# A change to a kernel

A Trainium2 kernel in Tile. Each change is traced through the code before it is run; then its result is given, and at the end why.

## The inputs

From the reference program:

~~~python
D_MODEL = 1024
BATCH = 1
SEQ = 2048
DEPTH = 1
MIX_WIDTH = D_MODEL
CONV_WIDTH = MIX_WIDTH // 2
SGU_WIDTH = MIX_WIDTH - CONV_WIDTH
HEAD_DIM = 64
CONV_HEADS = CONV_WIDTH // HEAD_DIM
SGU_HEADS = SGU_WIDTH // HEAD_DIM
CONV_K = 3
CHUNK = 128
IN_COLS = 3 * CONV_WIDTH + 2 * SGU_WIDTH
D_FF = ((8 * D_MODEL // 3 + 255) // 256) * 256
N_MOD = 6
EPS = 1e-6
kernel_name = "hybrid_shortconv_chunked_sgu_adaln"
_first_inputs = setup_inputs
_narrow_inputs = setup_inputs
_drawn_inputs = setup_inputs
def setup_inputs(seed: int = 0) -> dict:
    key = jax.random.key(seed)
    ks = jax.random.split(key, 20)
    f32 = jnp.float32
    nrm = lambda k, shape, scale: jax.random.normal(k, shape, f32) * scale
    gain = lambda k, shape: 1.0 + 0.02 * jax.random.normal(k, shape, f32)
    return {
        "x": nrm(ks[0], (BATCH, SEQ, D_MODEL), 1.0),
        "c": nrm(ks[1], (BATCH, D_MODEL), 1.0),
        "w_mod": nrm(ks[2], (DEPTH, D_MODEL, N_MOD * D_MODEL), D_MODEL ** -0.5),
        "b_mod": nrm(ks[3], (DEPTH, N_MOD * D_MODEL), 0.01),
        "norm_mix": gain(ks[4], (DEPTH, D_MODEL)),
        "w_in": nrm(ks[5], (DEPTH, D_MODEL, IN_COLS), D_MODEL ** -0.5),
        "conv_w": nrm(ks[6], (DEPTH, CONV_K, CONV_WIDTH), CONV_K ** -0.5),
        "v_norm": gain(ks[7], (DEPTH, SGU_WIDTH)),
        "w_s": nrm(ks[8], (DEPTH, SGU_HEADS, CHUNK, CHUNK), CHUNK ** -0.5),
        "b_s": gain(ks[9], (DEPTH, SGU_HEADS, CHUNK)),
        "out_norm_a": gain(ks[10], (DEPTH, CONV_WIDTH)),
        "out_norm_b": gain(ks[11], (DEPTH, SGU_WIDTH)),
        "w_out": nrm(ks[12], (DEPTH, MIX_WIDTH, D_MODEL), MIX_WIDTH ** -0.5),
        "norm_ffn": gain(ks[13], (DEPTH, D_MODEL)),
        "w_up": nrm(ks[14], (DEPTH, D_MODEL, 2 * D_FF), D_MODEL ** -0.5),
        "w_down": nrm(ks[15], (DEPTH, D_FF, D_MODEL), D_FF ** -0.5),
        "norm_final": gain(ks[16], (D_MODEL,)),
    }
def setup_inputs(seed=0):
    import zlib
    import numpy as np
    out = dict(_first_inputs(seed))
    spreads = {}
    factors = {'b_mod': 3.433,
     'norm_mix': 3.884,
     'v_norm': 8.0,
     'b_s': 8.0,
     'out_norm_a': 7.032,
     'out_norm_b': 7.067,
     'norm_ffn': 4.388,
     'norm_final': 2.906}
    for name, (base, spread) in spreads.items():
        noise = np.random.default_rng([zlib.crc32(name.encode()), seed]).standard_normal(out[name].shape)
        drawn = base * np.exp(spread * noise) if base else spread * noise
        out[name] = __import__('jax').numpy.asarray(drawn.astype(out[name].dtype))
    for name, factor in factors.items():
        out[name] = (out[name] * factor).astype(out[name].dtype)
    return out
def setup_inputs(seed=0):
    out = dict(_narrow_inputs(seed))
    wider = {'v_norm': 6.12, 'b_s': 4.27, 'out_norm_a': 3.33, 'out_norm_b': 3.36, 'norm_final': 3.24}
    for name, times in wider.items():
        mean = out[name].mean()
        out[name] = (mean + times * (out[name] - mean)).astype(out[name].dtype)
    return out
def setup_inputs(seed=0):
    import zlib
    import numpy as np
    out = dict(_drawn_inputs(seed))
    spreads = {}
    factors = {}
    for name, (base, spread) in spreads.items():
        noise = np.random.default_rng([zlib.crc32(name.encode()), seed]).standard_normal(out[name].shape)
        drawn = base * np.exp(spread * noise) if base else spread * noise
        out[name] = __import__('jax').numpy.asarray(drawn.astype(out[name].dtype))
    for name, factor in factors.items():
        out[name] = (out[name] * factor).astype(out[name].dtype)
    return out
~~~

## The kernel

This version passes the check below.

~~~python
from contextlib import ExitStack
import concourse.bass as bass
import concourse.tile as tile
from concourse import mybir
from concourse.masks import make_identity
from concourse._compat import with_exitstack
F32 = mybir.dt.float32
F32R = mybir.dt.float32r
AF = mybir.ActivationFunctionType
ALU = mybir.AluOpType
P = 128
S = 2048
D = 1024
CW = 512
FF = 2816
HD = 64
NH = 8
Q = 512
NQ = S // Q
NB = 2
QB = NQ // NB
KT = D // P
CT = CW // P
NJ = FF // P
EPS = 1e-6
HS = 0.375 ** 0.2
V_NMIX, V_NFFN, V_NFIN, V_ONA, V_ONB, V_CW, V_BMOD, V_BS = 0, 8, 16, 24, 28, 32, 44, 92
NVEC = 100
U_CONV, U_V, U_U, U_OUT, U_FF = 0, 12, 16, 20, 28
NU = U_FF + 3 * NJ
@with_exitstack
def trunk_kernel(
    ctx: ExitStack,
    tc: tile.TileContext,
    xT: bass.AP,
    crow: bass.AP,
    wpair: bass.AP,
    wmodT: bass.AP,
    vecs: bass.AP,
    vnorm: bass.AP,
    wsT: bass.AP,
    wts: bass.AP,
    outT: bass.AP,
):
    nc = tc.nc
    const = ctx.enter_context(tc.tile_pool(name="const", bufs=1))
    pool = ctx.enter_context(tc.tile_pool(name="pool", bufs=1))
    psum = ctx.enter_context(tc.tile_pool(name="psum", bufs=8, space=bass.MemoryType.PSUM))
    def ps_tile(name):
        return psum.tile([P, Q], F32, tag="ps", name=name)
    def hi_lo_tile(name):
        return pool.tile([P, 2, Q], F32R, tag="hT", name=name, bufs=16)
    def quad(tag, name, bufs, dt=F32):
        return pool.tile([P, 4, Q], dt, tag=tag, name=name, bufs=bufs)
    def tmp(name):
        return pool.tile([P, Q], F32, tag="t", name=name, bufs=6)
    cb = const.tile([P, D], F32, name="cb")
    vec = const.tile([P, NVEC], F32, name="vec")
    ones_d = const.tile([P, P], F32, name="ones_d")
    nc.vector.memset(ones_d, 1.0 / D)
    ones_c = const.tile([P, P], F32, name="ones_c")
    nc.vector.memset(ones_c, 1.0 / CW)
    eps_t = const.tile([P, 1], F32, name="eps_t")
    nc.vector.memset(eps_t, EPS * HS ** -2)
    ident = const.tile([P, P], F32, name="ident")
    make_identity(nc, ident)
    def vcol(i):
        return vec[:, i:i + 1]
    def rsqrt_into(r, ms, n):
        nc.scalar.activation(r, ms, AF.Abs_reciprocal_sqrt, bias=eps_t, scale=HS ** -2)
        y = tmp("y")[:, :n]
        a = tmp("a")[:, :n]
        nc.vector.tensor_mul(y, r, r)
        nc.vector.scalar_tensor_tensor(out=y, in0=ms, scalar=EPS, in1=y, op0=ALU.add, op1=ALU.mult)
        nc.vector.scalar_tensor_tensor(
            out=a, in0=y, scalar=-10.0 / 3.0 * HS ** 2, in1=y, op0=ALU.add, op1=ALU.mult
        )
        nc.vector.scalar_tensor_tensor(out=r, in0=a, scalar=5.0 * HS ** 4, in1=r, op0=ALU.add, op1=ALU.mult)
    def square_into(acc, src, first, add=None):
        if first:
            nc.scalar.activation(acc, src, AF.Square)
        else:
            sq = tmp("sq")[:, :src.shape[-1]]
            nc.scalar.activation(sq, src, AF.Square)
            (add or nc.vector).tensor_add(acc, acc, sq)
    def acc_tile(name):
        return pool.tile([P, Q], F32, tag="acc", name=name, bufs=3)
    def rms_rows(sums, ones, name, ms=None):
        n = sums[0].shape[-1]
        ms = (ms or ps_tile(f"ms_{name}"))[:, :n]
        for k, s in enumerate(sums):
            nc.tensor.matmul(ms, ones, s, start=k == 0, stop=k == len(sums) - 1)
        return rms_finish(ms, n, name)
    def rms_finish(ms, n, name):
        r = pool.tile([P, Q], F32, tag="R", name=f"R_{name}", bufs=2)[:, :n]
        rsqrt_into(r, ms, n)
        return r
    def split(dst, src, sub=None):
        nc.scalar.copy(dst[:, 0, :], src)
        (sub or nc.vector).tensor_sub(dst[:, 1, :], src, dst[:, 0, :].bitcast(F32))
    def weight_tile(name):
        return pool.tile([P, 2, 1024], F32R, tag="w", name=f"w_{name}", bufs=5)
    def weight(u, name, sub=None):
        raw = pool.tile([P, 1024], F32, tag="raw", name=f"raw_{name}", bufs=3)
        nc.sync.dma_start(raw, wts[u])
        w = weight_tile(name)
        split(w, raw, sub)
        return w
    def mm3(ps, l_hi, l_lo, r_hi, r_lo, start, stop):
        nc.tensor.matmul(ps, l_hi, r_hi, start=start, stop=False)
        nc.tensor.matmul(ps, l_hi, r_lo, start=False, stop=False)
        nc.tensor.matmul(ps, l_lo, r_hi, start=False, stop=stop)
    mod = const.tile([P, 48], F32, name="mod")
    gain = const.tile([P, 2, KT], F32, name="gain")
    def modulation(t, w):
        nc.vector.scalar_tensor_tensor(
            out=w, in0=w, scalar=1.0, in1=cb, op0=ALU.mult, op1=ALU.mult, accum_out=mod[:, t:t + 1]
        )
        nc.vector.tensor_add(mod[:, t:t + 1], mod[:, t:t + 1], vcol(V_BMOD + t))
    def gains(i, g0, kt):
        nc.vector.scalar_tensor_tensor(
            out=gain[:, i, kt:kt + 1], in0=mod[:, 24 * i + 8 + kt:24 * i + 9 + kt], scalar=1.0,
            in1=vcol(g0 + kt), op0=ALU.add, op1=ALU.mult,
        )
    todo = list(range(16, 48))
    def more_modulation(n):
        for _ in range(min(n, len(todo))):
            t = todo.pop(0)
            raw = pool.tile([P, 1024], F32, tag="raw", name=f"wm_{t}", bufs=3)
            nc.sync.dma_start(raw, wmodT[t - 16])
            modulation(t, raw)
            if 32 <= t < 40:
                gains(1, V_NFFN, t - 32)
    def scaled(dst, src, r, i, kt):
        nc.vector.scalar_tensor_tensor(
            out=dst, in0=src, scalar=gain[:, i, kt:kt + 1], in1=r, op0=ALU.mult, op1=ALU.mult
        )
    def shifted(u, i, kt, name):
        sh = mod[:, 24 * i + kt:24 * i + kt + 1]
        h = hi_lo_tile(f"h_{name}")
        nc.scalar.activation(h[:, 0, :], u, AF.Identity, bias=sh)
        nc.vector.scalar_tensor_tensor(
            out=h[:, 1, :], in0=u, scalar=sh, in1=h[:, 0, :].bitcast(F32), op0=ALU.add, op1=ALU.subtract
        )
        return h
    def modulated(src, r, i, kt, name):
        u = tmp(f"u_{name}")
        scaled(u, src, r, i, kt)
        return shifted(u, i, kt, name)
    def load_x_tile(q, kt):
        xt = pool.tile([P, Q], F32, tag="xin", name=f"xin_{q}_{kt}", bufs=8)
        nc.sync.dma_start(xt, xT[q, :, kt, :])
        return xt
    def load_x(q):
        return [load_x_tile(q, kt) for kt in range(KT)]
    def x_squares(q, xs, add=None):
        acc = acc_tile(f"sx_{q}")
        for kt in range(KT):
            square_into(acc, xs[kt], kt == 0, add)
        return acc
    halo = const.tile([P, CT, 2], F32, name="halo")
    nc.vector.memset(halo, 0.0)
    ws_sb = const.tile([P, NH, P], F32, name="ws_sb")
    vn_b = const.tile([P, CW], F32, name="vn_b")
    def sgu_consts():
        nc.sync.dma_start(ws_sb, wsT)
        nc.gpsimd.affine_select(
            out=ws_sb, in_=ws_sb, compare_op=ALU.is_ge, fill=0.0, base=0,
            pattern=[[0, NH], [1, P]], channel_multiplier=-1,
        )
        nc.sync.dma_start(vn_b, vnorm.partition_broadcast(P))
    def project(ps, w, hq, sl=slice(0, Q)):
        for kt in range(KT):
            ksl = slice(kt * P, kt * P + P)
            mm3(ps, w[:, 0, ksl], w[:, 1, ksl], hq[kt][:, 0, sl], hq[kt][:, 1, sl], kt == 0, kt == KT - 1)
    class Conv:
        def __init__(self, b):
            self.b = b
            self.ya = None
        def gate(self, ct, i, cg, hc, bg):
            b = self.b
            if self.ya is None:
                self.ya = [quad("x1", f"ya_{b}_{k}", 4) for k in range(QB)]
                self.acc = [acc_tile(f"sa_{b}_{k}") for k in range(QB)]
            cgs = tmp(f"cg_{b}_{ct}_{i}")
            nc.scalar.copy(cgs, cg)
            z = pool.tile([P, Q + 2], F32, tag="xin", name=f"z_{b}_{ct}_{i}", bufs=8)
            nc.vector.tensor_copy(z[:, 0:2], halo[:, ct, :])
            nc.vector.tensor_mul(z[:, 2:], hc, cgs)
            nc.vector.tensor_copy(halo[:, ct, :], z[:, Q:Q + 2])
            t = tmp(f"cv_{b}_{ct}_{i}")
            nc.scalar.mul(t, z[:, 0:Q], vcol(V_CW + ct))
            for k in (1, 2):
                nc.vector.scalar_tensor_tensor(
                    out=t, in0=z[:, k:k + Q], scalar=vcol(V_CW + 4 * k + ct), in1=t,
                    op0=ALU.mult, op1=ALU.add,
                )
            y = self.ya[i][:, ct, :]
            nc.vector.tensor_mul(y, bg, t)
            square_into(self.acc[i], y, ct == 0)
        def normalise(self, i):
            r = rms_rows([self.acc[i]], ones_c, f"a{self.b}_{i}")
            for ct in range(CT):
                nc.vector.tensor_mul(self.ya[i][:, ct, :], self.ya[i][:, ct, :], r)
        def split(self, i):
            return [scaled_split(self.ya[i][:, ct, :], vcol(V_ONA + ct), f"ya_{self.b}_{i}_{ct}")
                    for ct in range(CT)]
        def unit(self, u, sub=None):
            return weight(U_CONV + u, f"c{self.b}_{u}", sub)
        def first(self, n):
            m = n - n % 3
            return [(u, i) for us in (range(m), range(m, n)) for i in range(QB) for u in us]
        def ps(self, u, i):
            return ps_tile(f"c{self.b}_{u}_{i}")
        def rest(self, u0, pss, hT, extra):
            for u in range(u0, 3 * CT):
                w = self.unit(u)
                row = []
                for i in range(QB):
                    ps = self.ps(u, i)
                    project(ps, w, hT[i])
                    row.append(ps)
                pss.append(row)
                extra()
                if u % 3 == 2:
                    for i in range(QB):
                        self.gate(u // 3, i, *[row[i] for row in pss])
                    pss = []
    def scaled_split(src, col, name):
        h = hi_lo_tile(name)
        nc.scalar.mul(h[:, 0, :], src, col)
        nc.vector.scalar_tensor_tensor(
            out=h[:, 1, :], in0=src, scalar=col, in1=h[:, 0, :].bitcast(F32), op0=ALU.mult, op1=ALU.subtract
        )
        return h
    def token_rms(t, name):
        n = Q // P
        ms = pool.tile([P, n], F32, tag="ms", name=f"ms_{name}", bufs=2)
        for c in range(n):
            sq = tmp(f"sq_{name}")
            nc.scalar.activation(sq, t[:, c, :], AF.Square, accum_out=ms[:, c:c + 1])
        nc.vector.tensor_scalar_mul(ms, ms, 1.0 / CW)
        r = pool.tile([P, n], F32, tag="rt", name=f"rt_{name}", bufs=2)
        rsqrt_into(r, ms, n)
        return r
    def token_major(hq, ws, out, name, after=lambda c: None):
        for c in range(Q // P):
            ps = ps_tile(f"{name}_{c}")
            csl = slice(c * P, c * P + P)
            for kt in range(KT):
                h, w = hq[kt], ws[kt // 2]
                ksl = slice((kt % 2) * CW, (kt % 2) * CW + CW)
                mm3(ps, h[:, 0, csl], h[:, 1, csl], w[:, 0, ksl], w[:, 1, ksl], kt == 0, kt == KT - 1)
            nc.scalar.activation(out[:, c, :], ps, AF.Gelu_apprx_tanh)
            after(c)
    def spatial_gate(u, vn, name):
        pss = []
        for hp in range(NH // 2):
            ps = ps_tile(f"mx_{name}_{hp}").rearrange("p (h c d) -> p h c d", h=2, d=HD)
            for k in range(2):
                h = 2 * hp + k
                dsl = slice(h * HD, h * HD + HD)
                nc.tensor.matmul(ps[:, k], ws_sb[:, h, :], vn[:, :, dsl], start=True, stop=True)
            for k in range(2):
                h = 2 * hp + k
                dsl = slice(h * HD, h * HD + HD)
                nc.vector.scalar_tensor_tensor(
                    out=u[:, :, dsl], in0=ps[:, k], scalar=vcol(V_BS + h), in1=u[:, :, dsl],
                    op0=ALU.add, op1=ALU.mult,
                )
        r = token_rms(u, f"y_{name}")
        for c in range(Q // P):
            nc.vector.tensor_scalar_mul(u[:, c, :], u[:, c, :], r[:, c:c + 1])
    def channel_major(y, name):
        out = []
        for ct in range(CT):
            ps = ps_tile(f"tr_{name}_{ct}")
            for c in range(Q // P):
                csl = slice(c * P, c * P + P)
                nc.tensor.transpose(ps[:, csl], y[:, c, ct * P:ct * P + P], ident)
            out.append(scaled_split(ps, vcol(V_ONB + ct), f"yb_{name}_{ct}"))
        return out
    def mixer(b, hT, conv):
        wv = [weight(U_V + k, f"v{b}_{k}") for k in range(4)]
        vn = []
        for i in range(QB):
            v = quad("x1", f"v_{b}_{i}", 4)
            def after(c):
                if i == 0 and c in (1, 2):
                    conv.normalise(c - 1)
                if i == 0:
                    more_modulation(2)
            token_major(hT[i], wv, v, f"v{b}_{i}", after)
            r = token_rms(v, f"v{b}_{i}")
            for c in range(Q // P):
                nc.vector.scalar_tensor_tensor(
                    out=v[:, c, :], in0=v[:, c, :], scalar=r[:, c:c + 1], in1=vn_b, op0=ALU.mult, op1=ALU.mult
                )
            vn.append(v)
        more_modulation(len(todo))
        wu = [weight(U_U + k, f"u{b}_{k}") for k in range(4)]
        us = [quad("g", f"u_{b}_{i}", 3) for i in range(QB)]
        y = []
        token_major(hT[0], wu, us[0], f"u{b}_0")
        spatial_gate(us[0], vn[0], f"{b}_0")
        y.append(conv.split(0))
        def after(c):
            if c == 2:
                y[0] += channel_major(us[0], f"{b}_0")
        token_major(hT[1], wu, us[1], f"u{b}_1", after)
        spatial_gate(us[1], vn[1], f"{b}_1")
        y.append(conv.split(1))
        return y, lambda: channel_major(us[1], f"{b}_1")
    def out_proj(b, y, late):
        xq = [[quad("x1", f"x1_{b}_{i}_{k}", 4) for k in range(2)] for i in range(QB)]
        for k in range(2):
            for i in range(QB):
                nc.sync.dma_start(xq[i][k], xT[b * QB + i, :, 4 * k:4 * k + 4, :])
        nxt["xq"] = xq
        x1 = [[xq[i][dt // 4][:, dt % 4, :] for dt in range(KT)] for i in range(QB)]
        acc = [acc_tile(f"s1_{b}_{i}") for i in range(QB)]
        h2 = [[], []]
        for grp in range(2):
            ws = [weight(U_OUT + 4 * grp + k, f"o{b}_{grp}_{k}") for k in range(4)]
            for i in range(QB):
                for k in range(4):
                    dt = 4 * grp + k
                    ps = ps_tile(f"o{b}_{i}_{dt}")
                    project(ps, ws[k], y[i])
                    x = x1[i][dt]
                    nc.vector.scalar_tensor_tensor(
                        out=x, in0=ps, scalar=mod[:, 16 + dt:17 + dt], in1=x, op0=ALU.mult, op1=ALU.add
                    )
                    square_into(acc[i], x, dt == 0)
                    if (grp, i, k) == (0, 0, 1):
                        y[1] += late()
                    if (grp, i) == (1, 1):
                        if k == 0:
                            r = rms_rows([acc[0]], ones_d, f"1{b}_0")
                        for kt in ((), (0, 1, 2), (3, 4, 5), (6, 7))[k]:
                            h2[0].append(modulated(x1[0][kt], r, 1, kt, f"2_{b}_0_{kt}"))
        def second():
            r = rms_rows([acc[1]], ones_d, f"1{b}_1")
            return lambda: [modulated(x1[1][kt], r, 1, kt, f"2_{b}_1_{kt}") for kt in range(KT)]
        return x1, h2, second
    class Up:
        def __init__(self, b, j):
            self.b, self.j = b, j
            self.w = [weight(U_FF + 3 * j + k, f"gu{b}_{j}_{k}") for k in range(2)]
            self.g = quad("g", f"g_{b}_{j}", 3, F32R)
        def run(self, i, h, mid=lambda: None, sl=slice(0, Q)):
            pss = []
            for k in range(2):
                ps = ps_tile(f"gu{self.b}_{self.j}_{i}_{k}")[:, sl]
                project(ps, self.w[k], h, sl=sl)
                pss.append(ps)
                if k == 0:
                    mid()
            s = tmp(f"s_{self.b}_{self.j}_{i}")[:, sl]
            nc.scalar.activation(s, pss[0], AF.Silu)
            nc.vector.tensor_mul(s, pss[1], s)
            split(self.g[:, 2 * i:2 * i + 2, sl], s)
    class Down:
        def __init__(self, b, ups, x1):
            self.b, self.ups, self.x1 = b, ups, x1
            self.w = [weight(U_FF + 3 * u.j + 2, f"d{b}_{u.j}") for u in ups]
        def run(self, i, lead=0, after=lambda dt: None, sl=slice(0, Q)):
            n = len(self.ups)
            pss = {}
            def part(dt, k):
                if k == 0:
                    pss[dt] = ps_tile(f"d{self.b}_{self.ups[0].j}_{i}_{dt}")[:, sl]
                dsl = slice(dt * P, dt * P + P)
                w, g = self.w[k], self.ups[k].g
                mm3(pss[dt], w[:, 0, dsl], w[:, 1, dsl], g[:, 2 * i, sl], g[:, 2 * i + 1, sl],
                    k == 0, k == n - 1)
            for dt in range(lead):
                part(dt, 0)
            for dt in range(KT):
                for k in range(1 if dt < lead else 0, n):
                    part(dt, k)
                x = self.x1[i][dt][:, sl]
                nc.vector.scalar_tensor_tensor(
                    out=x, in0=pss[dt], scalar=mod[:, 40 + dt:41 + dt], in1=x, op0=ALU.mult, op1=ALU.add
                )
                after(dt)
    def final(x, dt, r):
        nc.vector.scalar_tensor_tensor(
            out=x, in0=x, scalar=vcol(V_NFIN + dt), in1=r, op0=ALU.mult, op1=ALU.mult
        )
    def store(b, i, xq, dt, n, sl=slice(0, Q)):
        d0 = dt + 1 - n
        nc.sync.dma_start(outT[b * QB + i, :, d0:dt + 1, sl], xq[i][d0 // 4][:, d0 % 4:d0 % 4 + n, sl])
    def ffn(b, x1, h2, second, early, last):
        ups = [Up(b, 0), Up(b, 1)]
        later = []
        ups[0].run(0, h2[0], mid=lambda: later.append(second()))
        h2[1] = later[0]()
        ups[1].run(0, h2[0])
        ups[0].run(1, h2[1])
        ups[1].run(1, h2[1])
        for j in range(2, NJ, 2):
            nxt = Up(b, j)
            for i in range(QB):
                nxt.run(i, h2[i])
                early(j, i)
            down = Down(b, ups, x1)
            for i in range(QB):
                down.run(i)
            ups = [nxt, Up(b, j + 1)]
            if j + 2 < NJ:
                for i in range(QB):
                    ups[1].run(i, h2[i])
        last(ups, Down(b, ups, x1))
    def start():
        n = 4
        ms = [ps_tile(f"ms_x{q}") for q in range(QB)]
        conv = Conv(0)
        pss = [[None] * QB for _ in range(n)]
        for u, i in conv.first(n):
            pss[u][i] = conv.ps(u, i)
        xs = [load_x(0), None]
        nc.sync.dma_start(cb, crow.partition_broadcast(P))
        nc.sync.dma_start(vec, vecs)
        for kt in range(KT):
            sq = tmp(f"sq0_{kt}")
            nc.scalar.activation(sq, xs[0][kt], AF.Square)
            nc.tensor.matmul(ms[0], ones_d, sq, start=kt == 0, stop=kt == KT - 1)
        nc.scalar.activation(cb, cb, AF.Silu)
        hT = [[], []]
        r = [None, None]
        ws = [weight_tile(f"c0_k{k}") for k in range(KT // 2)]
        def load(kt):
            pair = pool.tile([P, 2, D], F32, tag="x1", name=f"wp_{kt}", bufs=4)
            nc.sync.dma_start(pair, wpair[kt])
            raw = pool.tile([P, 1024], F32, tag="raw", name=f"raw_c0_k{kt}", bufs=3)[:, :n * P]
            nc.sync.dma_start(
                raw.rearrange("p (u c) -> p u c", u=n),
                wts[U_CONV:U_CONV + n, :, kt * P:kt * P + P].rearrange("u p c -> p u c"),
            )
            if kt == 2:
                xs[1] = []
                for k in range(2):
                    half = quad("g", f"x_1_{k}", 3)
                    nc.sync.dma_start(half, xT[1, :, 4 * k:4 * k + 4, :])
                    xs[1] += [half[:, t, :] for t in range(4)]
            modulation(kt, pair[:, 0, :])
            modulation(8 + kt, pair[:, 1, :])
            gains(0, V_NMIX, kt)
            split(ws[kt // 2][:, :, (kt % 2) * n * P:(kt % 2 + 1) * n * P], raw, nc.gpsimd)
        def step(i, kt):
            hT[i].append(modulated(xs[i][kt], r[i], 0, kt, f"1_{i}_{kt}"))
            h, w = hT[i][kt], ws[kt // 2]
            for u in range(n):
                o = (kt % 2 * n + u) * P
                mm3(pss[u][i], w[:, 0, o:o + P], w[:, 1, o:o + P], h[:, 0, :], h[:, 1, :],
                    kt == 0, kt == KT - 1)
        for kt in range(KT):
            load(kt)
            if kt == 0:
                r[0] = rms_finish(ms[0], Q, "x0")
            step(0, kt)
            if kt == 3:
                acc = x_squares(1, xs[1], nc.gpsimd)
            if kt == 4:
                nc.tensor.matmul(ms[1], ones_d, acc, start=True, stop=True)
                r[1] = rms_finish(ms[1], Q, "x1")
            if kt >= 5:
                step(1, 2 * (kt - 5))
                step(1, 2 * (kt - 5) + 1)
        step(1, 6)
        step(1, 7)
        sgu_consts()
        for i in range(QB):
            conv.gate(0, i, *[pss[u][i] for u in range(3)])
        conv.rest(n, pss[3:], hT, lambda: more_modulation(3))
        return hT, conv
    nxt = {}
    def early(j, i):
        q = QB
        if j + 6 == NJ and i == 0:
            xs = load_x(q)
            nxt["x"] = [xs]
            nxt["acc"] = x_squares(q, xs)
        if j + 4 == NJ and i == 0:
            r = rms_rows([nxt["acc"]], ones_d, f"x{q}")
            for kt in range(KT):
                scaled(nxt["x"][0][kt], nxt["x"][0][kt], r, 0, kt)
            nxt["h"] = [[], []]
    def transition(ups, down):
        b = 0
        x1, xq, h2, h = down.x1, nxt["xq"], nxt["h2"], nxt["h"]
        acc = [acc_tile(f"s2_{b}_{i}") for i in range(QB)]
        ups[1].run(0, h2[0])
        xs = []
        def after(dt):
            square_into(acc[0], x1[0][dt], dt == 0, nc.gpsimd)
            h[0].append(shifted(nxt["x"][0][dt], 0, dt, f"1_{QB}_{dt}"))
            xs.append(load_x_tile(QB + 1, dt))
        down.run(0, 4, after)
        ups[1].run(1, h2[1])
        sx = x_squares(QB + 1, xs, nc.gpsimd)
        r0 = rms_rows([acc[0]], ones_d, f"f{b}_0")
        conv = Conv(1)
        n = 4
        ws = [conv.unit(u, nc.gpsimd) for u in range(3)]
        r3 = []
        def after(dt):
            square_into(acc[1], x1[1][dt], dt == 0, nc.gpsimd)
            final(x1[0][dt], dt, r0)
            if dt % 4 == 3:
                store(b, 0, xq, dt, 4)
            if dt == 3:
                r3.append(rms_rows([sx], ones_d, f"x{QB + 1}"))
        down.run(1, 4, after)
        ws.append(conv.unit(3, nc.gpsimd))
        pss = [[None] * QB for _ in range(n)]
        ms = ps_tile(f"ms_f{b}_1")
        for u, i in conv.first(n):
            pss[u][i] = conv.ps(u, i)
        for i in range(QB):
            for u in range(n):
                project(pss[u][i], ws[u], h[i])
                if (i, u) == (0, 0):
                    for kt in range(KT):
                        h[1].append(modulated(xs[kt], r3[0], 0, kt, f"1_{QB + 1}_{kt}"))
                if (i, u) == (0, 2):
                    r1 = rms_rows([acc[1]], ones_d, f"f{b}_1", ms)
                    conv.gate(0, 0, *[row[0] for row in pss[:3]])
                    for dt in range(KT):
                        final(x1[1][dt], dt, r1)
                        if dt % 4 == 3:
                            store(b, 1, xq, dt, 4)
                if (i, u) == (1, 2):
                    conv.gate(0, 1, *[row[1] for row in pss[:3]])
        conv.rest(n, pss[3:], h, lambda: None)
        nxt["conv"] = conv
    def ending(ups, down):
        b = NB - 1
        x1, xq, h2 = down.x1, nxt["xq"], nxt["h2"]
        n = Q // 2
        pieces = [(0, slice(0, Q)), (1, slice(0, n)), (1, slice(n, Q))]
        for k, (i, sl) in enumerate(pieces):
            def mid():
                if k:
                    i0, sl0 = pieces[k - 1]
                    r = rms_rows(sums, ones_d, f"f{b}_{k - 1}")
                    for dt in range(KT):
                        final(x1[i0][dt][:, sl0], dt, r)
                        if dt % 4 == 3:
                            store(b, i0, xq, dt, 4, sl0)
            ups[1].run(i, h2[i], mid, sl)
            acc = acc_tile(f"s2_{b}_{k}")[:, sl]
            sums = [acc]
            def after(dt):
                x = x1[i][dt][:, sl]
                if dt < KT - 2:
                    square_into(acc, x, dt == 0, nc.gpsimd)
                else:
                    sq = tmp("sq")[:, sl]
                    nc.scalar.activation(sq, x, AF.Square)
                    sums.append(sq)
            down.run(i, 4, after, sl)
        i, sl = pieces[-1]
        r = rms_rows(sums, ones_d, f"f{b}_2")
        for dt in range(KT):
            final(x1[i][dt][:, sl], dt, r)
            if dt % 2:
                store(b, i, xq, dt, 2, sl)
    hT, conv = start()
    for b in range(NB):
        y, late = mixer(b, hT, conv)
        x1, h2, second = out_proj(b, y, late)
        nxt["h2"] = h2
        if b + 1 < NB:
            ffn(b, x1, h2, second, early, transition)
            hT, conv = nxt["h"], nxt["conv"]
        else:
            ffn(b, x1, h2, second, lambda j, i: None, ending)
def _columns(a):
    return a.reshape(-1, P).T
def _k_tiles(w):
    return w.reshape(-1, P, w.shape[1]).transpose(1, 0, 2)
def _layouts(x, c, w_mod, b_mod, norm_mix, w_in, conv_w, v_norm, w_s, b_s,
             out_norm_a, out_norm_b, w_out, norm_ffn, w_up, w_down, norm_final):
    import numpy as np
    units = []
    for ct in range(CT):
        for k in (1, 2, 0):
            o = k * CW + ct * P
            units.append(_k_tiles(w_in[0][:, o:o + P]))
    for o in (2048, 1536):
        for k in range(4):
            units.append(_k_tiles(w_in[0][2 * k * P:(2 * k + 2) * P, o:o + CW]))
    for dt in range(KT):
        units.append(_k_tiles(w_out[0][:, dt * P:dt * P + P]))
    for j in range(NJ):
        units.append(_k_tiles(w_up[0][:, j * P:j * P + P]))
        units.append(_k_tiles(w_up[0][:, FF + j * P:FF + j * P + P]))
        units.append(w_down[0][j * P:j * P + P])
    pairs = w_mod[0].T.reshape(6, KT, P, D)[:2].transpose(1, 2, 0, 3)
    vecs = np.concatenate(
        [_columns(norm_mix[0]), _columns(norm_ffn[0]), _columns(norm_final), _columns(out_norm_a[0]),
         _columns(out_norm_b[0]), _columns(conv_w[0].reshape(-1)), _columns(b_mod[0]), b_s[0].T], axis=1)
    return {
        "xT": x[0].T.reshape(KT, P, NQ, Q).transpose(2, 1, 0, 3),
        "crow": c[0],
        "wpair": pairs,
        "wmodT": w_mod[0].T.reshape(48, P, D)[16:],
        "vecs": vecs,
        "vnorm": v_norm[0],
        "wsT": w_s[0].transpose(2, 0, 1),
        "wts": np.stack([u.reshape(P, 1024) for u in units]),
    }
def kernel(**inputs):
    import numpy as np
    import concourse.bacc as bacc
    from concourse.bass_utils import run_bass_kernel_spmd
    nc = bacc.Bacc("TRN2", target_bir_lowering=False, num_devices=1, dynamic_dma_scratch_size=1024)
    arrays, args = {}, []
    for name, a in _layouts(**{k: np.asarray(v) for k, v in inputs.items()}).items():
        a = np.ascontiguousarray(a)
        arrays[f"in_{name}"] = a
        args.append(nc.dram_tensor(f"in_{name}", a.shape, mybir.dt.from_np(a.dtype), kind="ExternalInput").ap())
    out = nc.dram_tensor("outT", (NQ, P, KT, Q), F32, kind="ExternalOutput").ap()
    with tile.TileContext(nc) as tc:
        trunk_kernel(tc, *args, out)
    r = run_bass_kernel_spmd(nc, [arrays], core_ids=[0])
    got = r.results[0]["outT"]
    return np.ascontiguousarray(got.transpose(0, 3, 2, 1)).reshape(1, S, D)
~~~

## The check

Each version is built for the chip and then run in the instruction-level simulator with its race detector on. The run must end, and the outputs must be finite and agree with the reference within bounds. A version can fail by a data race, a semaphore race, a deadlock, NaN or inf, wrong values, a read of memory that it has not written, or a refusal by the build. The simulator fills memory that was never written with NaN and refuses most reads of bytes that still belong to an earlier tile. Tile gives a tile its slot at its first write; tiles of one tag take their slots in the order in which the code first writes them, while other ready work may be reordered; a deadlock over slots is found when the kernel is built.

## Change 1, to the kernel above

~~~diff
--- before.py
+++ after.py
@@ -98,8 +98,9 @@
     def split(dst, src, sub=None):
         nc.scalar.copy(dst[:, 0, :], src)
         (sub or nc.vector).tensor_sub(dst[:, 1, :], src, dst[:, 0, :].bitcast(F32))
-    def weight_tile(name):
-        return pool.tile([P, 2, 1024], F32R, tag="w", name=f"w_{name}", bufs=5)
+    def weight_tile(name, other=False):
+        tag, bufs = ("g", 3) if other else ("w", 5)
+        return pool.tile([P, 2, 1024], F32R, tag=tag, name=f"w_{name}", bufs=bufs)
     def weight(u, name, sub=None):
         raw = pool.tile([P, 1024], F32, tag="raw", name=f"raw_{name}", bufs=3)
         nc.sync.dma_start(raw, wts[u])
@@ -177,6 +178,7 @@
         def __init__(self, b):
             self.b = b
             self.ya = None
+            self.begun = set()
         def gate(self, ct, i, cg, hc, bg):
             b = self.b
             if self.ya is None:
@@ -197,7 +199,8 @@
                 )
             y = self.ya[i][:, ct, :]
             nc.vector.tensor_mul(y, bg, t)
-            square_into(self.acc[i], y, ct == 0)
+            square_into(self.acc[i], y, i not in self.begun)
+            self.begun.add(i)
         def normalise(self, i):
             r = rms_rows([self.acc[i]], ones_c, f"a{self.b}_{i}")
             for ct in range(CT):
@@ -413,68 +416,75 @@
                     ups[1].run(i, h2[i])
         last(ups, Down(b, ups, x1))
     def start():
-        n = 4
-        ms = [ps_tile(f"ms_x{q}") for q in range(QB)]
+        n = 8
+        c_sb = pool.tile([P, 1024], F32, tag="raw", name="c_sb", bufs=3)[:1, :]
+        nc.sync.dma_start(c_sb, crow)
+        xs = load_x(0)
+        nc.sync.dma_start(vec, vecs)
+        for k in range(2):
+            ps = ps_tile(f"c_{k}")
+            nc.tensor.matmul(ps, ones_d[:1, :], c_sb[:, k * Q:k * Q + Q], start=True, stop=True)
+            nc.scalar.activation(cb[:, k * Q:k * Q + Q], ps, AF.Silu, scale=float(D))
+        ms = ps_tile("ms_x0")
         conv = Conv(0)
-        pss = [[None] * QB for _ in range(n)]
-        for u, i in conv.first(n):
-            pss[u][i] = conv.ps(u, i)
-        xs = [load_x(0), None]
-        nc.sync.dma_start(cb, crow.partition_broadcast(P))
-        nc.sync.dma_start(vec, vecs)
+        pss = [conv.ps(u, 0) for u in range(n)]
+        acc = acc_tile("sx_0")
         for kt in range(KT):
-            sq = tmp(f"sq0_{kt}")
-            nc.scalar.activation(sq, xs[0][kt], AF.Square)
-            nc.tensor.matmul(ms[0], ones_d, sq, start=kt == 0, stop=kt == KT - 1)
-        nc.scalar.activation(cb, cb, AF.Silu)
-        hT = [[], []]
-        r = [None, None]
-        ws = [weight_tile(f"c0_k{k}") for k in range(KT // 2)]
-        def load(kt):
+            if kt < KT // 2:
+                sq = tmp(f"sq0_{kt}")
+                nc.scalar.activation(sq, xs[kt], AF.Square)
+                nc.tensor.matmul(ms, ones_d, sq, start=kt == 0, stop=False)
+            else:
+                square_into(acc, xs[kt], kt == KT // 2)
+        nc.tensor.matmul(ms, ones_d, acc, start=False, stop=True)
+        h0 = []
+        for kt in range(KT):
             pair = pool.tile([P, 2, D], F32, tag="x1", name=f"wp_{kt}", bufs=4)
             nc.sync.dma_start(pair, wpair[kt])
-            raw = pool.tile([P, 1024], F32, tag="raw", name=f"raw_c0_k{kt}", bufs=3)[:, :n * P]
+            raw = pool.tile([P, 1024], F32, tag="raw", name=f"raw_c0_k{kt}", bufs=3)
             nc.sync.dma_start(
                 raw.rearrange("p (u c) -> p u c", u=n),
                 wts[U_CONV:U_CONV + n, :, kt * P:kt * P + P].rearrange("u p c -> p u c"),
             )
-            if kt == 2:
-                xs[1] = []
-                for k in range(2):
-                    half = quad("g", f"x_1_{k}", 3)
-                    nc.sync.dma_start(half, xT[1, :, 4 * k:4 * k + 4, :])
-                    xs[1] += [half[:, t, :] for t in range(4)]
             modulation(kt, pair[:, 0, :])
             modulation(8 + kt, pair[:, 1, :])
             gains(0, V_NMIX, kt)
-            split(ws[kt // 2][:, :, (kt % 2) * n * P:(kt % 2 + 1) * n * P], raw, nc.gpsimd)
-        def step(i, kt):
-            hT[i].append(modulated(xs[i][kt], r[i], 0, kt, f"1_{i}_{kt}"))
-            h, w = hT[i][kt], ws[kt // 2]
+            w = weight_tile(f"c0_k{kt}", kt >= 5)
+            split(w, raw, nc.gpsimd)
+            if kt == 0:
+                r = rms_finish(ms, Q, "x0")
+            h = modulated(xs[kt], r, 0, kt, f"1_0_{kt}")
+            h0.append(h)
             for u in range(n):
-                o = (kt % 2 * n + u) * P
-                mm3(pss[u][i], w[:, 0, o:o + P], w[:, 1, o:o + P], h[:, 0, :], h[:, 1, :],
-                    kt == 0, kt == KT - 1)
-        for kt in range(KT):
-            load(kt)
-            if kt == 0:
-                r[0] = rms_finish(ms[0], Q, "x0")
-            step(0, kt)
-            if kt == 3:
-                acc = x_squares(1, xs[1], nc.gpsimd)
-            if kt == 4:
-                nc.tensor.matmul(ms[1], ones_d, acc, start=True, stop=True)
-                r[1] = rms_finish(ms[1], Q, "x1")
-            if kt >= 5:
-                step(1, 2 * (kt - 5))
-                step(1, 2 * (kt - 5) + 1)
-        step(1, 6)
-        step(1, 7)
+                sl = slice(u * P, u * P + P)
+                mm3(pss[u], w[:, 0, sl], w[:, 1, sl], h[:, 0, :], h[:, 1, :], kt == 0, kt == KT - 1)
+        xs = load_x(1)
+        acc = x_squares(1, xs)
+        row = {(u, 0): ps for u, ps in enumerate(pss)}
+        ws = {}
+        def unit(u, i, h):
+            if u not in ws:
+                ws[u] = conv.unit(u)
+            row[u, i] = conv.ps(u, i)
+            project(row[u, i], ws[u], h)
+        def gate(ct, i):
+            conv.gate(ct, i, *[row[3 * ct + k, i] for k in range(3)])
+        gate(0, 0)
+        gate(1, 0)
+        unit(8, 0, h0)
+        r = rms_rows([acc], ones_d, "x1")
+        h1 = [modulated(xs[kt], r, 0, kt, f"1_1_{kt}") for kt in range(KT)]
+        gate(2, 0)
         sgu_consts()
-        for i in range(QB):
-            conv.gate(0, i, *[pss[u][i] for u in range(3)])
-        conv.rest(n, pss[3:], hT, lambda: more_modulation(3))
-        return hT, conv
+        for u in (9, 10, 11):
+            unit(u, 0, h0)
+        gate(3, 0)
+        for u in (9, 10, 11, 8, 6, 7, 0, 1, 2, 3, 4, 5):
+            unit(u, 1, h1)
+            more_modulation(3)
+            if u in (11, 7, 2, 5):
+                gate(u // 3, 1)
+        return [h0, h1], conv
     nxt = {}
     def early(j, i):
         q = QB
~~~

### Trace

1. The hunks in order.
- `weight_tile(name, other=False)`: a weight tile may take tag "g" (3 slots) instead of "w" (5 slots).
- `Conv.__init__` adds `self.begun`. `gate` uses it in place of `ct == 0` as the first-square flag on the "acc" tiles.
- `start()`: `c_sb` (tag "raw") and two K=1 matmuls into PSUM tiles `c_0` and `c_1` now build `cb`.
- `ms` is accumulated from four direct squares plus `acc`.
- `n = 8` units are accumulated for row block 0 only, in 8 PSUM tiles. Their weights take "w" for kt 0 to 4 and "g" for kt 5 to 7.
- `xs = load_x(1)` puts row block 1 in tag "xin" (8 slots); it was in "g" before.
- `unit`/`gate` helpers replace `conv.rest` for b=0, with new orders of units and gates.

2. `weight_tile`. Shape [P, 2, 1024] F32R is 8 KiB per partition, and a "g" quad [P, 4, 512] is also 8 KiB, so no slot grows. Three "g" slots serve kt = 5, 6 and 7. Their readers are the mm3 calls of the same trip, so the slots are free before `us` in the mixer. This closes.

3. `begun`. For i=0 the first gate is ct 0; for i=1 it is ct 3, after units 9, 10, 11. Each i writes its acc tile by Square on its first gate and adds afterwards. In batch 1 both i start at ct 0. The halo needs gate(ct, 0) before gate(ct, 1) for each ct, and the code order has that. This closes by `self.begun.add(i)`.

4. `cb`. ones_d[:1, :] is [1, 128] and c_sb is [1, 512] per half, so out = c/1024 on all 128 partitions in one bank. `scale=float(D)` restores c exactly, and Silu writes both halves of cb. The DMA source `crow` is one-dimensional (1024) against a [1, 1024] destination. Element counts agree; whether the builder insists on equal ranks is not printed, so nothing rests on it.

5. `ms`. kt 0 starts the group, kt 1 to 3 add, and `acc` over kt 4 to 7 ends it. All eight squares enter once. `rms_finish(ms...)` reads it in trip kt = 0, before the first mm3 of that trip, which needs h and therefore r.

6. PSUM slots through the main loop. Tag "ps" has 8 slots. c_0 and c_1 are released by the Silus, and ms takes one. pss[0..7] are first written at kt = 0. pss[7] needs the slot of ms, whose readers in `rsqrt_into` come first and do not depend on pss. After the loop all 8 slots hold pss[0..7].

7. "xin" slots. xs of block 0 fills 8 slots; each is released by its `scaled` in `modulated`. `xs = load_x(1)` then first-writes 8 tiles. The next first-write in this tag is `z` in gate(0, 0), which comes later in code order, so z waits until one of the block 1 tiles is released. Block 1 tile kt has two readers: the Square in `x_squares(1, xs)` and `scaled` inside `modulated(xs[kt], r, ...)`. The latter needs the new `r`.

8. Suspicion: can that `r` be made before z has a slot? `r = rms_rows([acc], ones_d, "x1")` writes a new PSUM tile ms_x1. In tag order it follows the tile of `unit(8, 0, h0)`. So two slots must be freed from pss[0..7].

9. Releases available without z. gate(0, 0) gets cg = pss[0], hc = pss[1], bg = pss[2]. `nc.scalar.copy(cgs, cg)` needs no z, so pss[0] is released, and c0_8_0 takes that slot. pss[1] is released by `nc.vector.tensor_mul(z[:, 2:], hc, cgs)`, which needs z. pss[2] is released by `tensor_mul(y, bg, t)`, where t comes from z. c0_8_0 itself is read only in gate(2, 0).

10. Question: could gate(1, 0) free pss[3] by its own scalar copy? That copy first-writes `cgs` c 1_0 in tag "t". Tag "t" tiles are first written in code order, and `t = tmp("cv_0_0_0")` of gate(0, 0) comes before it. Its first write is `nc.scalar.mul(t, z[:, 0:Q], ...)`, which needs z. So the copy in gate(1, 0) waits behind z also. pss[6] and pss[7] are read only in gate(2, 0), after `r`. Second release: none.

11. The cycle, then. z_0_0_0 waits for an "xin" slot from block 1. That slot waits for `scaled` with r of x1. r waits for ms_x1. ms_x1 waits for a second "ps" slot. That slot waits for an instruction that needs z_0_0_0, directly or through tag order in "t". Reordering of other ready work does not help, because each edge is a data dependence or the first-write order of a tag. In the passing code block 1 was held in "g", so z took slots that block 0 had already left.

12. Remaining places. "acc" has 3 slots: sx_1, sa_0_0 and sa_0_1 fit after sx_0 is read by its matmul. "x1": ya tiles follow the wp pairs, released by `modulation`. "w": c0_8 to c0_11 hold 4 slots, c0_6 takes the fifth, and c0_7 follows the release of c0_9, which is used first in the last loop. "hT": h0 and h1 fill exactly 16. Each `row` entry is written before its gate. These close.

13. Weighing. The slot cycle between "xin" and "ps" is certain on every schedule and would be found when the kernel is built. The rank of the `crow` copy is the only earlier unknown and is not shown to be refused. The forecast is a deadlock over slots.

Verdict before the run: it deadlocks (chance of passing: 5 in 100).

### Result

The version deadlocked.

~~~text
DeadlockException: Deadlock detected!
Tile z_0_0_0_522 (needed by I-523, InstTensorCopy from kernel.py::190) is waiting for a slot of tag 'xin' of pool 'pool' (bufs=8); all of that tag's slots are held by xin_1_0_477, xin_1_1_479, xin_1_2_481, xin_1_3_483, xin_1_4_485, xin_1_5_487, xin_1_6_489, xin_1_7_491.
Tile ms_x1_576 (needed by I-577, InstMatmult from kernel.py::92) is waiting for a slot of tag 'ps' of pool 'psum' (bufs=8); all of that tag's slots are held by c0_1_0_110, c0_2_0_111, c0_3_0_112, c0_4_0_113, c0_5_0_114, c0_6_0_115, c0_7_0_116, c0_8_0_551.
Tile w_c0_7_951 (needed by I-952, InstTensorCopy from kernel.py::99) is waiting for a slot of tag 'w' of pool 'pool' (bufs=5); all of that tag's slots are held by w_c0_10_675, w_c0_11_705, w_c0_6_909, w_c0_8_548, w_c0_9_645.
Tile wm_37_1082 (needed by I-1083, InstDMACopy from kernel.py::131) is waiting for a slot of tag 'raw' of pool 'pool' (bufs=3); all of that tag's slots are held by raw_c0_0_1007, raw_c0_1_1052, raw_c0_7_949.
If the tiles on a line above must be live at the same time, raise bufs= for their tag or give some of them another tag.
  line 636, in kernel: with tile.TileContext(nc) as tc:
~~~

## Why change 1 failed

Another version passed the same check. Against the failing version:

~~~diff
--- before.py
+++ after.py
@@ -458,7 +458,11 @@
             for u in range(n):
                 sl = slice(u * P, u * P + P)
                 mm3(pss[u], w[:, 0, sl], w[:, 1, sl], h[:, 0, :], h[:, 1, :], kt == 0, kt == KT - 1)
-        xs = load_x(1)
+        xs = []
+        for k in range(2):
+            half = quad("x1", f"x_1_{k}", 4)
+            nc.sync.dma_start(half, xT[1, :, 4 * k:4 * k + 4, :])
+            xs += [half[:, t, :] for t in range(4)]
         acc = x_squares(1, xs)
         row = {(u, 0): ps for u, ps in enumerate(pss)}
         ws = {}
~~~

The message names two waits that close a cycle. `xs = load_x(1)` first-writes eight tiles of tag 'xin', which has `bufs=8`, so `z_0_0_0` of `gate(0, 0)` has no slot. Each xin_1 tile is held until `scaled` inside `modulated(xs[kt], r, ...)` reads it. That `r` comes from `rms_rows([acc], ones_d, "x1")`, whose `ms_x1` needs a 'ps' slot.

The eight 'ps' slots are held by c0_1 to c0_8. Only c0_0 was freed, by `nc.scalar.copy(cgs, cg)`, and `unit(8, 0, h0)` took its slot. c0_1 waits for z directly, and c0_2 waits for `t`, which is made from z. c0_3 waits because `cgs` of `gate(1, 0)` is in tag "t" behind `cv_0_0_0`, which reads z. The remaining held tiles are read later still. The lines on w_c0_7 and wm_37 are likely consequences.

The rule is stated under "The check": tiles of one tag are first written in code order. In the kernel that passed first, block 1 lay in tag "g", so z found 'xin' slots that block 0 had left.

The repair replaces `xs = load_x(1)` by two `quad("x1", f"x_1_{k}", 4)` tiles. 'xin' is then free for z, and the two halves plus two `ya` quads fill the four 'x1' slots. This cures the cycle.

On a chip. The build stops while the instructions are being ordered, so no program exists and nothing reaches a chip.

The trace in hindsight. Steps 7 to 11 decided it: all eight 'xin' slots under block 1, one 'ps' slot freed and taken by c0_8, and no second release before z. The message lists the same holders, c0_1 to c0_8, and the same waiting tiles, z_0_0_0 and ms_x1. Step 12's count for "w" also matches the five holders named there; its wait on c0_9 is downstream of the cycle and stands in the passing version too. Step 4 left open whether `nc.sync.dma_start(c_sb, crow)` is accepted with unequal ranks; the passing version keeps that line, so the build takes it.

To carry over. When a change moves loaded tiles into a tag that a later stage also allocates from, list what releases each held slot, and check that no release depends, through another full tag or through first-write order, on the tile that is waiting.
